# A change to a kernel

A Trainium2 kernel in raw Bass. Each change is traced through the code before it is run; then its result is given, and at the end why.

## The inputs

From the reference program:

~~~python
D_MODEL = 1024
BATCH = 1
SEQ = 512
DEPTH = 1
CHUNK = 64
Q_BLOCK = 128
HEAD_DIM = 64
N_DIFF_HEADS = 4
N_SB_HEADS = 8
DIFF_WIDTH = N_DIFF_HEADS * 2 * HEAD_DIM
SB_WIDTH = N_SB_HEADS * HEAD_DIM
MIX_WIDTH = DIFF_WIDTH + SB_WIDTH
IN_WIDTH = 3 * MIX_WIDTH
D_FF = 4 * D_MODEL
ROPE_THETA = 10000.0
NORM_EPS = 1e-6
N_MOD = 6
DEPTH_2 = 2
N_MIXERS = 2
EXPAND = 2
D_INNER = EXPAND * D_MODEL
CONV_WIDTH = 31
CONV_IN_PROJ = 3 * D_INNER
RET_HEADS = 4
RET_QK_DIM = D_MODEL // RET_HEADS
RET_V_DIM = D_INNER // RET_HEADS
RET_IN_PROJ = 2 * RET_HEADS * RET_QK_DIM + 2 * D_INNER
CHUNK_2 = 128
ROPE_BASE = 10000.0
EPS = 1e-6
N_CONV_LAYERS = (DEPTH_2 + 1) // 2
N_RET_LAYERS = DEPTH_2 // 2
_first_inputs = second_inputs
_narrow_inputs = second_inputs
M_HEADS = 8
M_DQK = 64
M_DV = 128
M_QK = M_HEADS * M_DQK
M_V = M_HEADS * M_DV
M_CONV = 4
S_HEADDIM = 64
S_INNER = D_MODEL
S_HEADS = S_INNER // S_HEADDIM
S_GROUPS = 4
S_STATE = 128
S_CONV = 4
D_FF_3 = 2752
FFN_CONV = 3
def setup_inputs(seed=0):
    out = dict(first_inputs(seed))
    for name, value in second_inputs(seed + 1).items():
        if name != "x":
            out[name + "_2"] = value
    for name, value in third_inputs(seed + 2).items():
        if name != "x":
            out[name + "_3"] = value
    return out
def setup_inputs(seed=0):
    import zlib
    import numpy as np
    out = dict(_drawn_inputs(seed))
    spreads = {}
    factors = {'mix_norm_g': 3.235, 'lambda_q1': 5.858, 'lambda_k2': 8.0, 'diff_subln_g': 4.43}
    for name, (base, spread) in spreads.items():
        noise = np.random.default_rng([zlib.crc32(name.encode()), seed]).standard_normal(out[name].shape)
        drawn = base * np.exp(spread * noise) if base else spread * noise
        out[name] = __import__('jax').numpy.asarray(drawn.astype(out[name].dtype))
    for name, factor in factors.items():
        out[name] = (out[name] * factor).astype(out[name].dtype)
    return out
~~~

## The kernel

This version passes the check below. Parts that the changes do not touch are left out, as marked.

~~~python
import math
from contextlib import ExitStack, contextmanager
import concourse.bass as bass
import numpy as np
from concourse import mybir
F32 = mybir.dt.float32
F32R = mybir.dt.float32r
I32 = mybir.dt.int32
ALU = mybir.AluOpType
ACT = mybir.ActivationFunctionType
AX_X = mybir.AxisListType.X
ds = bass.ds
P = 128
S = 512
NB = S // P
D = 1024
KC = D // P
# ... lines 18 to 32 left out
EXP_AND_LOG = "natural_log_exp_and_others"
def constants():
# ... lines 35 to 44 left out
    sq = {
# ... lines 46 to 70 left out
def _two_pi_parts():
    rest, parts = 2.0 * math.pi, []
# ... lines 73 to 82 left out
def col(st, name, c, rows=P):
# ... lines 84 to 86 left out
def sems(nc, ctx, prefix, names):
    taken = {s.num for s in FINISHED}
    made = []
    for n in names.split():
        s = ctx.enter_context(nc.semaphore(f"{prefix}_{n}"))
        while s.num in taken:
            s = ctx.enter_context(nc.semaphore(f"{prefix}_{n}_instead_of_{s.num}"))
        made.append(s)
    CURRENT.extend(made)
    SEMS_OF.setdefault(id(ctx), []).extend(made)
    return made
class Part:
    def __init__(self, ctx):
        self.ctx, self.programs, self.inner = ctx, {}, []
# ... lines 101 to 110 left out
def meeting(nc, name):
    ctx = ExitStack()
    met, = sems(nc, ctx, name, "met")
# ... lines 114 to 142 left out
        before = meeting(nc, f"{name}{n}")
        for engine in ("sync", "gpsimd"):
# ... lines 145 to 165 left out
def load_parts(nc, st, t):
    ctx = ExitStack()
    (cleared, const_in, rows_in, x_in, turned, params_out, xt_turned, x_out,
     lam_done, c_in, c_act, squares_in, first_rows_in, skip_in) = sems(
# ... lines 170 to 174 left out
    moves, r, st.col0 = [], 0, {}
# ... lines 176 to 178 left out
        st.col0[name] = r
# ... lines 180 to 222 left out
    def _(act):
# ... lines 224 to 233 left out
        for c in range(KC):
            act.wait_ge(xt_turned, c + 1)
            act.activation(st.X[:, c, :], st.PS[:, c % 4, :], ACT.Copy).then_inc(x_out, 1)
# ... lines 237 to 291 left out
    def _(act):
        act.wait_ge(turned, 2)
        act.activation(st.params[:, P:5 * P], st.PS[:, 4, :], ACT.Copy)
        act.activation(st.params[:, 5 * P:n_rows], st.PS[:, 5, 0:tail_rows], ACT.Copy).then_inc(params_out, 1)
# ... lines 296 to 312 left out
def modulation_parts(nc, st, t, c_act, first_turned, norm_sum):
    ctx = ExitStack()
# ... lines 315 to 317 left out
    landed = sems(nc, ctx, "ada", " ".join(f"landed{s}" for s in range(N)))
    free = sems(nc, ctx, "ada", " ".join(f"free{s}" for s in range(N)))
    asked, added, by_pe, later_added, later_summed = sems(
# ... lines 321 to 329 left out
    part, rest, later_v = (Part(c) for c in (ctx, ExitStack(), ExitStack()))
# ... lines 331 to 351 left out
    def _(pe):
        column = lambda n, b: st.PS[:, 6, 2 * n + b:2 * n + b + 1]
        def add_up(k):
            pe.wait_ge(added, k + 1)
# ... lines 356 to 385 left out
    def _(dve):
        dve.wait_ge(c_act, 1)
        for k, n in enumerate(by_dve):
            dve.wait_ge(landed[n % N], 16 * (n // N) + 16)
            accumulate(dve, SLOT(n % N), sums[:, 2 * k, :], sums[:, 2 * k + 1, :])
            dve.drain().then_inc(added, 1)
# ... lines 392 to 399 left out
    @rest.vector
# ... lines 401 to 417 left out
    def sum_later(n0, n1):
        sums_of = Part(ExitStack())
        @sums_of.tensor
        def _(pe):
            pe.wait_ge(later_added, n1)
            for n in range(n0, n1):
                for b in range(2):
                    mm = pe.matmul(st.PS[:, 6, 2 * (first + n) + b:2 * (first + n) + b + 1],
                                   later_sums[:, n, b * P:(b + 1) * P], st.ones[:, 0:1], start=True, stop=True)
# ... lines 427 to 437 left out
    return part, rest, load_later, later_v, later_pe, later_end, first_slot_read
def norm_part(nc, st, name, src, width, eps, gain, shift=None, out=None, split=None, centre=False,
              silu=False, times=None, tmp=None, scratch=None, src_ready=None, banks=(4, 5), banks_free=None):
    ctx = ExitStack()
    n = len(src)
    squared, added, rstd_in, scaled = sems(nc, ctx, name, "squared added rstd scaled")
    total, centred = sems(nc, ctx, name, "total centred") if centre else [None, None]
    silued, timed = sems(nc, ctx, name, "silued timed") if silu else [None] * 2
    hi_in, lo_in = sems(nc, ctx, name, "hi lo") if split else [None, None]
    scratch = st.spare[:, 0:6, :] if scratch is None else scratch
    mean, rstd = (scratch[:, k, :] for k in (4, 5))
    NSQ = 4
    TOTAL, SUMSQ = (st.PS[:, k, :] for k in banks)
    sq = scratch[:, 0:NSQ, :]
# ... lines 452 to 454 left out
    part.out_ready = lambda c: (scaled, c + 1)
    part.ready = lambda k: (lo_in, k + 1)
    @part.tensor
    def _(pe):
        if banks_free:
            pe.wait_ge(*banks_free())
        if centre:
            for c in range(n):
                pe.wait_ge(*src_ready(c))
                mm = pe.matmul(TOTAL, st.ones, src[c], start=(c == 0), stop=(c == n - 1))
            mm.then_inc(total, 1)
        for c in range(n):
            pe.wait_ge(squared, c + 1)
            pe.matmul(SUMSQ, st.ones, sq[:, c % NSQ, :], start=(c == 0), stop=(c == n - 1)).then_inc(added, 1)
    @part.scalar
    def _(act):
        act.drain()
        for c in range(n):
            if centre:
                act.wait_ge(centred, c + 1)
            elif src_ready:
                act.wait_ge(*src_ready(c))
            if c >= NSQ:
                act.wait_ge(added, c - NSQ + 1)
            act.activation(sq[:, c % NSQ, :], src[c], ACT.Square).then_inc(squared, 1)
        act.wait_ge(added, n)
        act.activation(sq[:, 0, :], SUMSQ, ACT.Ln, bias=st.eps_col(eps), scale=1.0 / width)
        act.drain()
        act.activation(rstd, sq[:, 0, :], ACT.Exp, scale=-0.5).then_inc(rstd_in, 1)
        def hi(c):
            if times:
                act.wait_ge(timed, c + 1)
            if shift and not silu and not out:
                act.activation(split[0][c], y[c], ACT.Identity, bias=shift[c]).then_inc(hi_in, 1)
            else:
                act.activation(split[0][c], y[c], ACT.Copy).then_inc(hi_in, 1)
        LAG = 3 if silu else 0
        for c in range(n + LAG):
            if c < n and (silu or split or shift_after):
                act.wait_ge(scaled, c + 1)
# ... lines 495 to 499 left out
            if split and c >= LAG:
                hi(c - LAG)
    @part.vector
    def _(dve):
        dve.drain()
        if centre:
            dve.wait_ge(total, 1)
            dve.tensor_scalar(mean, TOTAL, 1.0 / width, None, ALU.mult)
            dve.drain()
            for c in range(n):
                dve.tensor_tensor(src[c], src[c], mean, ALU.subtract).then_inc(centred, 1)
        dve.wait_ge(rstd_in, 1)
        b_folded = shift and not silu and not out
        def lo(c):
            dve.wait_ge(hi_in, c + 1)
            dve.scalar_tensor_tensor(split[1][c], y[c], shift[c] if b_folded else 0.0,
                                     split[0][c].bitcast(F32), ALU.add, ALU.subtract).then_inc(lo_in, 1)
        MULT, LO = 2, (5 if times else 3)
        dve.drain()
        for c in range(n + LO):
            if c < n:
                dve.scalar_tensor_tensor(y[c], src[c], gain[c], rstd, ALU.mult, ALU.mult).then_inc(scaled, 1)
# ... lines 522 to 524 left out
            if split and c >= LO:
                lo(c - LO)
    return part
def first_norm_parts(nc, st, src, eps, gain, shift, hi, lo, scratch, eps_in):
    ctx = ExitStack()
    squared, added, rstd_in, scaled, hi_in, lo_in = sems(nc, ctx, "n1", "squared added rstd scaled hi lo")
    sums, apply = Part(ctx), Part(ExitStack())
    SUMSQ, rstd = st.PS[:, 5, :], st.PS[:, 5, :]
    y = [st.PS[:, 4, :], st.PS[:, 7, :]]
    def norm_sum(pe, c):
        pe.wait_ge(squared, c + 1)
        pe.matmul(SUMSQ, st.ones, scratch[:, c % 4, :], start=(c == 0), stop=(c == KC - 1)).then_inc(added, 1)
    @sums.scalar
    def _(act):
        act.drain()
        for c in range(KC):
            if c >= 4:
                act.wait_ge(added, c - 3)
            act.activation(scratch[:, c % 4, :], src[c], ACT.Square).then_inc(squared, 1)
        act.wait_ge(added, KC)
        act.wait_ge(*eps_in)
        act.activation(scratch[:, 0, :], SUMSQ, ACT.Ln, bias=st.eps_col(eps), scale=1.0 / D)
        act.drain()
        act.activation(rstd, scratch[:, 0, :], ACT.Exp, scale=-0.5).then_inc(rstd_in, 1)
    @apply.scalar
    def _(act):
        for c in range(KC):
            act.wait_ge(scaled, c + 1)
            act.activation(hi[c], y[c % 2], ACT.Identity, bias=shift[c]).then_inc(hi_in, 1)
    @apply.vector
    def _(dve):
        def low(c):
            dve.wait_ge(hi_in, c + 1)
            dve.scalar_tensor_tensor(lo[c], y[c % 2], shift[c], hi[c].bitcast(F32),
                                     ALU.add, ALU.subtract).then_inc(lo_in, 1)
        dve.wait_ge(rstd_in, 1)
        dve.drain()
        for c in range(KC + 2):
# ... lines 563 to 565 left out
            if c < KC:
                dve.scalar_tensor_tensor(y[c % 2], src[c], gain[c], rstd, ALU.mult, ALU.mult).then_inc(scaled, 1)
    return sums, apply, norm_sum, lambda k: (lo_in, k + 1)
class EarlyNorm:
    def __init__(self, nc, st, name, src_seg, eps, gain, split, shift=None, inner=None, scratch=19):
        self.nc, self.st, self.src, self.eps, self.gain, self.split = nc, st, src_seg, eps, gain, split
        self.shift, self.inner = shift, inner
        self.ctx = ExitStack()
        (self.raw_hi, self.raw_lo, self.squared, self.added, self.total, self.rstd_in, self.made, self.hi_in,
         self.lo_in) = sems(
            nc, self.ctx, name, "raw_hi raw_lo squared added total rstd made hi lo")
        self.shift_total, self.last_total = (1, 2) if shift else (None, 1)
        self.first_made = KC + 1
        if inner:
            self.mixed, self.gained, self.rescaled = sems(nc, self.ctx, name, "mixed gained rescaled")
# ... lines 581 to 585 left out
        self.sq = [[A[:, scratch + 2 + 2 * k + j, :] for j in range(2)] for k in range(n)]
# ... lines 587 to 589 left out
        self.rstd = st.PS[:, 6, :]
        self.scales = [1.0] if not inner else [None, 1.0]
        src_seg.after = self.after_tile
# ... lines 593 to 595 left out
    def ready(self, k):
        return self.lo_in, k + 1
    def halves_of_squares(self, c):
        if c == 0:
            return self.acc
        if c >= 6:
            return [q[c - 6] for q in self.sq]
        return [self.st.PS[:, 4 + c % 2, :]] if not self.inner else [self.st.PS[:, 4 + k, :] for k in range(2)]
    def scalar(self, act):
        st, X = self.st, self.st.X
        def squares(c):
            act.wait_ge(*self.src.result_ready(c))
            if not self.inner and 3 <= c < 6:
                act.wait_ge(self.added, c - 2)
            if self.inner and 2 <= c < 6:
                act.wait_ge(self.added, c - 1)
            for k, out in enumerate(self.halves_of_squares(c)):
                ins = act.activation(out, X[:, c, :], ACT.Square,
                                     scale=self.inner[0][c] if self.inner and k == 0 else D ** -0.5)
            ins.then_inc(self.squared, 1)
        def raw(c):
            act.activation(self.RH[c], X[:, c, :], ACT.Copy, scale=self.gain[c]).then_inc(self.raw_hi, 1)
        act.preload_act_table_set(EXP_AND_LOG)
# ... lines 619 to 625 left out
        act.wait_ge(self.total, self.last_total)
# ... lines 627 to 633 left out
        act.activation(self.rstd, self.acc[0], ACT.Exp, scale=-0.5).then_inc(self.rstd_in, 1)
        act.activation(self.wide, self.acc[0], ACT.Exp, scale=-0.5).then_inc(self.rstd_in, 1)
        if self.inner:
            act.activation(self.inner[2], self.acc[1], ACT.Exp, scale=-0.5).then_inc(self.rstd_in, 1)
        for c in range(8):
            act.wait_ge(self.made, c + 1)
            y = st.PS[:, 4 + c % 2, :]
            if self.shift:
                act.activation(self.split[0][c], y, ACT.Identity, bias=self.shift[c]).then_inc(self.hi_in, 1)
            else:
                act.activation(self.split[0][c], y, ACT.Copy).then_inc(self.hi_in, 1)
        for c in range(8 * bool(self.inner)):
            act.activation(X[:, c, :], X[:, c, :], ACT.Copy, scale=self.inner[3][c]).then_inc(self.gained, 1)
    def raw_low(self, dve, c):
        dve.wait_ge(self.raw_hi, c + 1)
        dve.scalar_tensor_tensor(self.RL[c], self.st.X[:, c, :], self.gain[c], self.RH[c].bitcast(F32),
                                 ALU.mult, ALU.subtract).then_inc(self.raw_lo, 1)
    def after_tile(self, dve, i, p):
        for c in (4 * i + 2 * p, 4 * i + 2 * p + 1):
# ... lines 653 to 655 left out
            if c:
                dve.wait_ge(self.squared, c + 1)
# ... lines 658 to 660 left out
                ins.then_inc(self.added, 1)
    def vector(self, dve):
        st, X = self.st, self.st.X
# ... lines 664 to 666 left out
        if self.inner:
            e = self.inner[1]
            dve.wait_ge(self.total, self.last_total)
            dve.tensor_scalar(self.sq[1][0], self.sums[1], e, None, ALU.add)
            dve.tensor_scalar(self.acc[1], self.sums[1], e, None, ALU.add).then_inc(self.mixed, 1)
            dve.drain()
            dve.scalar_tensor_tensor(self.acc[0], self.sq[1][0], self.eps, self.sums[0],
                                     ALU.mult, ALU.add).then_inc(self.mixed, 1)
        dve.wait_ge(self.rstd_in, 1)
        def low(c):
            dve.wait_ge(self.hi_in, c + 1)
            dve.scalar_tensor_tensor(self.split[1][c], st.PS[:, 4 + c % 2, :], self.shift[c] if self.shift else 0.0,
                                     self.split[0][c].bitcast(F32), ALU.add, ALU.subtract).then_inc(self.lo_in, 1)
        for c in range(9):
            if c >= 2:
                low(c - 2)
                dve.drain()
            if c < 8:
                dve.scalar_tensor_tensor(st.PS[:, 4 + c % 2, :], X[:, c, :], self.gain[c], self.rstd,
                                         ALU.mult, ALU.mult).then_inc(self.made, 1)
        low(7)
    def tensor_shift(self, pe, wh, wl):
        if not self.shift:
            return
        vec, out = self.st.vec, self.st.PS[:, 7, :]
        for b in range(2):
            for k in range(KC):
                for n, w in enumerate((wh, wl)):
                    mm = pe.matmul(out[:, 2 * b:2 * b + 2], w[:, k, b * P:(b + 1) * P], vec[:, k, :],
                                   start=(k == 0 and n == 0), stop=(k == KC - 1 and n == 1))
        mm.then_inc(self.total, 1)
    def tensor_sums(self, pe):
        pe.wait_ge(self.added, 5)
        pe.wait_ge(self.squared, 8)
        for out, a, q in zip(self.sums, self.acc, self.sq):
            for n, x in enumerate((a, q[0], q[1])):
                mm = pe.matmul(out, self.st.ones, x, start=(n == 0), stop=(n == 2))
        mm.then_inc(self.total, 1)
    def take(self, dve, acc):
        st = self.st
        dve.wait_ge(self.rstd_in, 2)
        wide = self.wide.rearrange("p (o n) -> p o n", o=1).to_broadcast([P, 2, S])
        dve.tensor_tensor(self.first, acc, wide, ALU.mult)
        if self.shift:
            dve.wait_ge(self.total, self.shift_total)
            v = st.vec_sum
            dve.tensor_copy(v[:, 0:4], st.PS[:, 7, 0:4])
            dve.drain()
            parts = v[:, 0:4].rearrange("p (b n) -> p b n", n=2)
            dve.tensor_tensor(v[:, 4:6], parts[:, :, 0], parts[:, :, 1], ALU.add)
            dve.drain()
            for b in range(2):
                dve.tensor_scalar(self.first[:, b, :], self.first[:, b, :], v[:, 4 + b:5 + b], None, ALU.add)
# ... lines 720 to 734 stand in the diff
        scratch = st.spare if scratch is None else scratch
        spare = lambda k: scratch[:, k, :]
        bank = lambda k: st.PS[:, k, :]
        self.acc, self.rest, self.rest_sq = spare(0), spare(1), spare(2)
        self.sq = [spare(k) for k in ((3, 4, 5, 6, 12, 13, 14, 15) if pre else range(3, 11))]
        self.own = [spare(7), spare(9), spare(8), spare(9), spare(8), spare(9), spare(10), spare(11)]
        self.TOTAL, self.SUMSQ, self.REST = bank(4), bank(5), bank(7)
        self.pivot = self.offset = bank(6)
        self.square_mean = bank(4)
# ... lines 744 to 750 stand in the diff
        self.part.tensor(self.tensor)
        if split:
            self.beside = lambda pool, i, p: self.second_half(pool) if isinstance(i, int) and (i, p) == (0, 0) else None
        else:
            self.part.gpsimd(self.second_half)
    def ready(self, k):
        return self.lo_in, k + 1
    def after_tile(self, dve, i, p):
        X = self.st.X
        for c in (4 * i + 2 * p, 4 * i + 2 * p + 1):
            if not 1 <= c < self.EARLY:
                continue
            dve.drain()
            if self.pre:
                dve.wait_ge(self.gained, c + 1)
                dve.tensor_tensor(self.own[0], self.own[0], self.own[c], ALU.add)
            dve.tensor_tensor(self.acc, X[:, 0, :] if c == 1 else self.acc, X[:, c, :],
                              ALU.add).then_inc(self.added, 1)
        if (i, p) == (1, 0):
            dve.wait_ge(self.pivot_in, 1)
            for c in range(self.EARLY):
                dve.tensor_tensor(X[:, c, :], X[:, c, :], self.pivot, ALU.subtract).then_inc(self.centred, 1)
    def within_tile(self, pe, i, p, k):
        if (i, p) != (1, 1):
            return
        if k == self.sums_at:
# ... lines 777 to 804 stand in the diff
        if not self.pre:
            act.preload_act_table_set(EXP_AND_LOG)
        def own(c):
            act.wait_ge(*self.src.result_ready(c))
            if 3 <= c < 6:
                act.wait_ge(self.added, c - 2)
            act.activation(self.own[c], X[:, c, :], ACT.Square, scale=self.weight)
            act.drain()
            act.activation(X[:, c, :], X[:, c, :], ACT.Copy, scale=self.pre[0][c]).then_inc(self.gained, 1)
        def square(c):
            act.wait_ge(self.centred, c + 1)
            act.activation(self.sq[c], X[:, c, :], ACT.Square).then_inc(self.squared, 1)
        for c in range(self.EARLY if self.pre else 0):
            own(c)
        act.wait_ge(self.total, 1)
        act.activation(self.pivot, self.TOTAL, ACT.Copy, scale=1.0 / (self.EARLY * P)).then_inc(self.pivot_in, 1)
        for c in range(self.EARLY):
            square(c)
        for c in (6, 7) if self.pre else ():
# ... lines 824 to 829 stand in the diff
        act.activation(self.rstd, self.sq[0], ACT.Exp, scale=-0.5).then_inc(self.rstd_in, 1)
        if not self.split:
            for c in range(KC):
                act.wait_ge(self.scaled, c + 1)
                act.activation(X[:, c, :], X[:, c, :], ACT.Identity, bias=self.bias[c]).then_inc(self.hi_in, 1)
            return
        for c in range(KC):
            act.wait_ge(self.scaled, c + 1)
            act.activation(self.split[0][c], X[:, c, :], ACT.Identity, bias=self.bias[c]).then_inc(self.hi_in, 1)
        for c in range(KC):
            act.wait_ge(self.lo_in, c + 1)
# ... lines 841 to 847 stand in the diff
    def vector(self, dve):
        X = self.st.X
        dve.drain()
        for c in (6, 7):
# ... lines 852 to 868 stand in the diff
        def low(c):
            dve.wait_ge(self.hi_in, c + 1)
            dve.scalar_tensor_tensor(self.split[1][c], X[:, c, :], self.bias[c], self.split[0][c].bitcast(F32),
                                     ALU.add, ALU.subtract).then_inc(self.lo_in, 1)
        LAG = 1
        for c in range(KC + LAG):
            if c < KC:
                if c >= self.HALF:
                    dve.wait_ge(self.taken_off, c - self.HALF + 1)
                dve.scalar_tensor_tensor(X[:, c, :], X[:, c, :], self.gain[c], self.rstd,
                                         ALU.mult, ALU.mult).then_inc(self.scaled, 1)
            if c >= LAG and self.split:
                low(c - LAG)
def vector_halves(st, dve, columns):
    dve.tensor_copy(st.vec[:, :, 0], columns)
    dve.drain()
    dve.tensor_tensor(st.vec[:, :, 1], columns, st.vec[:, :, 0].bitcast(F32), ALU.subtract)
def split_part(nc, st, name, src, hi, lo):
    ctx = ExitStack()
    made, hi_in, lo_in = sems(nc, ctx, name, "made hi lo")
    part = Part(ctx)
    part.ready = lambda k: (lo_in, k + 1)
    @part.scalar
    def _(act):
        act.wait_ge(made, 1)
        for c in range(len(src)):
            act.activation(hi[c], src[c], ACT.Copy).then_inc(hi_in, 1)
    @part.vector
    def _(dve):
        dve.drain().then_inc(made, 1)
        for c in range(len(src)):
            dve.wait_ge(hi_in, c + 1)
            dve.tensor_tensor(lo[c], src[c], hi[c].bitcast(F32), ALU.subtract).then_inc(lo_in, 1)
    return part
class Phase:
    def __init__(self, col0, act=None, dve=None, order=None, takes=None, more=None, act_more=None, halves=None):
        self.col0, self.act, self.dve, self.more, self.act_more = col0, act, dve, more, act_more
        self.halves = halves
        self.order = order or ("act+dve" if act and dve else "act" if act else "dve")
        self.takes = takes
        self.stages = self.order in ("act+dve", "dve+act", "gate")
class Seg:
    def __init__(self, w, rhs, rounds, phases, stride=2 * TW, mode="features", row0=0, rows=D, width=TW, ready=None, pieces=None):
        self.w, self.rhs, self.rounds, self.phases, self.mode = w, rhs, rounds, phases, mode
        self.row0, self.rows, self.stride, self.width, self.ready = row0, rows, stride, width, ready
        self.k_order, self.pieces = None, pieces
        self.made_by = self.beside = self.beside_load = self.after = self.early = self.within = None
        self.among = False
        for p, ph in enumerate(phases):
# ... lines 918 to 965 left out
def weights_sems(nc, name):
    ctx = ExitStack()
    return ctx, sems(nc, ctx, name, "landed0 landed1 acc_free0 acc_free1 split_done multiplied staged posted "
                                    "taken asked made rounded")
def weights_part(st, ctx, weight_sems, steps):
# ... lines 971 to 993 left out
        before = sum((g.base + q) % 2 == slot for q in range(p))
# ... lines 995 to 1005 left out
    def among_products(pe, g, j, ks):
# ... lines 1007 to 1012 left out
        hi, lo = g.rhs
        wh, wl = st.Wh[:, slot], st.Wl[:, slot]
        blocks = [(b, min(P, g.width - b * P)) for b in range(2) if g.width > b * P]
        for k in ks:
            for b, m in blocks:
                for n, (w, x) in enumerate(((wh, hi), (wh, lo), (wl, hi))):
# ... lines 1019 to 1062 left out
    def _(dve):
        def seg(g):
# ... lines 1065 to 1069 left out
            for t, turn, slot, i, p in seg_tiles(dve, g):
# ... lines 1071 to 1082 left out
                if ph.halves:
                    ins.then_inc(made, 1)
                    hi, lo = (h[:, ds(i * 4 + 2 * p, 2), :] for h in ph.halves)
                    dve.wait_ge(rounded, g.made_at(i, p))
                    ins = dve.tensor_tensor(lo, st.stage[:, p, :, :], hi.bitcast(F32), ALU.subtract)
# ... lines 1088 to 1095 left out
    def _(pool):
        pool.nop().then_inc(split_done, SLOTS)
        def seg(g):
            full, rem = divmod(g.rows, P)
            parts = [(P, slice(0, full))] + ([(rem, slice(full, full + 1))] if rem else [])
            for t, turn, slot, i, p in seg_tiles(pool, g, peel=g.beside is not None):
# ... lines 1102 to 1108 left out
                for rows, k0, k1 in [(P, k, min(k + 2, full)) for k in range(0, full, 2)] + \
                        ([(rem, full, full + 1)] if rem else []):
                    k = slice(k0, k1)
                    ins = pool.tensor_tensor(st.Wl[0:rows, slot, k, 0:g.width],
                                             st.raw_slot(slot)[0:rows, k, 0:g.width],
                                             st.Wh[0:rows, slot, k, 0:g.width].bitcast(F32), ALU.subtract)
# ... lines 1115 to 1121 left out
    def _(pe):
        def seg(g):
            parts = kparts(g)
            for t, turn, slot, i, p in seg_tiles(pe, g):
# ... lines 1126 to 1129 left out
                hi, lo = g.rhs
# ... lines 1131 to 1139 left out
                for k, rows, b, m in order:
                    if g.within and b == 0:
                        g.within(pe, i, p, k)
# ... lines 1143 to 1148 left out
                    for n, (w, x) in enumerate(((wh, hi), (wh, lo), (wl, hi))):
# ... lines 1150 to 1152 left out
                        else:
                            out = acc[0:m, b, :]
                            lhs, rhs = w[0:rows, k, b * P:b * P + m], x[0:rows, k, :]
                            if early:
                                rhs = (early.RH if x is hi else early.RL)[k]
# ... lines 1158 to 1162 left out
    def _(act):
        for s in range(SLOTS):
            act.nop().then_inc(freed[s], 1)
        def round_stage(g, ph, i, p):
            act.wait_ge(made, g.made_at(i, p))
            act.activation(ph.halves[0][:, ds(i * 4 + 2 * p, 2), :], st.stage[:, p, :, :],
                           ACT.Copy).then_inc(rounded, 1)
# ... lines 1170 to 1198 left out
def to_chunks(st, c0, func=ACT.Copy, scale=1.0, step=4):
# ... lines 1200 to 1202 left out
def to_tokens(view):
    def act(e, acc, i, p):
        return e.activation(view[:, :, ds(i * (2 * TW) + p * TW, TW)],
                            acc.rearrange("p b (h n) -> p (b h) n", h=2), ACT.Copy)
# ... lines 1207 to 1215 left out
def add_to_x(st, gate=None, x_scale=1.0):
# ... lines 1217 to 1228 left out
def rope_parts(nc, st, t, tables_free, groups=((0, 4, 1), (5, 2, 6), (3, 7))):
    ctx = ExitStack()
    tables_in, rotated, by_sin, done = sems(nc, ctx, "rope", "tables_in rotated by_sin done")
# ... lines 1232 to 1241 left out
    def group(chunks_of):
        part = Part(ExitStack())
        @part.tensor
        def _(pe):
            for c in chunks_of:
# ... lines 1247 to 1249 left out
                pe.matmul(ROTATED(c), st.sq["rot"], st.A[:, c, :], start=True, stop=True).then_inc(rotated, 1)
# ... lines 1251 to 1263 left out
def attention_part(nc, st, rope_done, hi, lo):
    ctx = ExitStack()
    (scored, maxed, exped, weighted, turned, wt_copied, summed, squared, ss_in, rstd_in, head_out) = sems(
        nc, ctx, "diff", "scored maxed exped weighted turned wt_copied summed squared ss rstd head_out")
    z_in, logged, sp_in, joined, suffixed, a_in, pv_done, pair_out, opened, hi_in, lo_in = sems(
        nc, ctx, "stick", "z logged softplus joined suffixed a pv pair_out opened hi lo")
    later_of, first_of = (lambda h: 2 * h + 1), (lambda h: 2 * h + 2)
    DH, SH, scale = DIFF_W // P, 8, 64 ** -0.5
# ... lines 1272 to 1294 left out
    def _(pe):
# ... lines 1296 to 1305 left out
        def turn(n):
# ... lines 1307 to 1310 left out
            if qb == 1 and h:
                pe.wait_ge(rstd_in, h)
# ... lines 1313 to 1315 left out
        def weigh(n):
            h, qb = divmod(n, NB)
            pe.wait_ge(wt_copied, n + 1)
            if qb == 0 and h:
                pe.wait_ge(squared, h)
# ... lines 1321 to 1323 left out
            if qb == NB - 1:
                mm.then_inc(summed, 1)
        def square_sum(h):
            pe.wait_ge(squared, h + 1)
            pe.wait_ge(wt_copied, min(NB * h + NB + 1, last))
            pe.matmul(TURNED, st.ones, SQ, start=True, stop=True).then_inc(ss_in, 1)
# ... lines 1330 to 1402 left out
    def _(act):
# ... lines 1404 to 1429 left out
        def copy_pair(c):
            act.wait_ge(pv_done, 2 * c + 2)
            act.activation(st.A[:, 12 + c, :], S_OUT, ACT.Copy).then_inc(pair_out, 1)
# ... lines 1433 to 1441 left out
        def copy_wt(n):
            act.wait_ge(turned, n + 1)
            w = (n % NB + 1) * P
            act.activation(WT(n)[:, 0:w], TURNED[:, 0:w], ACT.Copy).then_inc(wt_copied, 1)
        def head_square(h):
            act.wait_ge(summed, h + 1)
            act.activation(SQ, D_OUT, ACT.Square)
            act.activation(st.A[:, h, :], D_OUT, ACT.Copy)
            act.drain().then_inc(squared, 1)
        def head_rstd(h):
# ... lines 1452 to 1456 left out
            act.activation(RSTD, LN, ACT.Exp, scale=-0.5).then_inc(rstd_in, 1)
        def high(c):
            if c < DH:
                act.wait_ge(head_out, c + 1)
            act.activation(hi[c], RESULT[c], ACT.Copy).then_inc(hi_in, 1)
# ... lines 1462 to 1490 left out
    def _(dve):
# ... lines 1492 to 1530 left out
        def head_norm(h):
            dve.wait_ge(rstd_in, h + 1)
            dve.scalar_tensor_tensor(st.A[:, h, :], st.A[:, h, :], st.subln, RSTD,
                                     ALU.mult, ALU.mult).then_inc(head_out, 1)
        def low(c):
            dve.wait_ge(hi_in, SPLIT.index(c) + 1)
            dve.tensor_tensor(lo[c], RESULT[c], hi[c].bitcast(F32), ALU.subtract).then_inc(lo_in, 1)
# ... lines 1538 to 1566 left out
def rotary_parts(nc, st, t, memory_free, chunk_ready):
    ctx = ExitStack()
    pos_in, angled, sine = sems(nc, ctx, "rotary", "pos angled sine")
# ... lines 1570 to 1581 left out
        act.activation(half_sin, ang, ACT.Sin, scale=0.5).then_inc(sine, 1)
# ... lines 1583 to 1616 left out
def retention_part(nc, st, t):
    ctx = ExitStack()
    decay_in, scored, decayed, pv_done, copied, squared, added, ss_in, rstd_in, normed = sems(
# ... lines 1620 to 1630 left out
    def _(pe):
# ... lines 1632 to 1647 left out
        def square_sum(h):
            pe.wait_ge(added, 3 * (h + 1))
            if h:
                pe.wait_ge(rstd_in, h)
            pe.matmul(st.PS[:, 6, :], st.ones, SUM(h), start=True, stop=True).then_inc(ss_in, 1)
# ... lines 1653 to 1663 left out
    def _(act):
        act.preload_act_table_set(EXP_AND_LOG)
        def rstd(h):
# ... lines 1667 to 1669 left out
            act.activation(SUM(h), SUM(h), ACT.Exp, scale=-0.5).then_inc(rstd_in, 1)
        for h in range(RET_HEADS):
            if h >= 2:
                act.wait_ge(normed, 4 * (h - 1))
            for e in range(4):
                act.wait_ge(pv_done, NB * h + e + 1)
                if e and 3 * h + e > 2:
                    act.wait_ge(added, 3 * h + e - 2)
                act.activation(SQ(h, e), st.PS[:, 2 + e, :], ACT.Square).then_inc(squared, 1)
                act.activation(O(h, e), st.PS[:, 2 + e, :], ACT.Copy).then_inc(copied, 1)
# ... lines 1680 to 1683 left out
    def _(dve):
# ... lines 1685 to 1692 left out
        def add(h, e):
            dve.wait_ge(squared, NB * h + e + 1)
            dve.tensor_tensor(SUM(h), SUM(h), SQ(h, e), ALU.add)
            dve.drain().then_inc(added, 1)
        def norm(h):
            dve.wait_ge(rstd_in, h + 1)
# ... lines 1699 to 1728 left out
def gates_parts(nc, st, rows_ready):
    ctx = ExitStack()
    biased, logged, scanned, turned, m_ready, floor_in = sems(nc, ctx, "gates", "biased logged scanned turned m floor")
    hs = slice(0, M_HEADS)
    g_i, g_f, t1, t2, F, negM, floor, one = (st.A[hs, c, :] for c in range(24, 32))
    part, rest = Part(ctx), Part(ExitStack())
    @part.vector
    def _(dve):
# ... lines 1737 to 1746 left out
        dve.tensor_tensor(g_i, g_i, F, ALU.subtract).then_inc(scanned, 1)
# ... lines 1748 to 1770 left out
        act.activation(t1, t1, ACT.Exp, scale=-1.0)
# ... lines 1772 to 1774 left out
        act.activation(floor, t2, ACT.Exp, scale=-1.0).then_inc(floor_in, 1)
# ... lines 1776 to 1785 left out
def mlstm_part(nc, st, beside, rows_beside):
    ctx = ExitStack()
    (scored, spread, exped, weighted, pv_done, kept, squared, measured, rstd_in, scaled, turned, head_out) = sems(
# ... lines 1789 to 1804 left out
    def _(pe):
# ... lines 1806 to 1828 left out
        def turn(h):
            pe.wait_ge(scaled, h + 1)
# ... lines 1831 to 1864 left out
    def _(act):
        def squares(h):
            act.wait_ge(kept, h + 1)
            if h >= 2:
                act.wait_ge(squared, h - 1)
# ... lines 1870 to 1872 left out
            ins.then_inc(squared, 1)
        def rstd(g):
# ... lines 1875 to 1877 left out
            act.activation(group(R, g), group(LN, g), ACT.Exp, scale=-0.5).then_inc(rstd_in, 1)
# ... lines 1879 to 1908 left out
    def _(dve):
# ... lines 1910 to 1915 left out
        def measure(g):
            dve.wait_ge(squared, GROUP * (g + 1))
# ... lines 1918 to 1923 left out
        def scale(h):
            dve.wait_ge(rstd_in, h // GROUP + 1)
# ... lines 1926 to 1928 left out
            ins.then_inc(scaled, 1)
# ... lines 1930 to 1962 left out
def steps_parts(nc, st, rows_ready):
    ctx = ExitStack()
    biased, logged, rate_in, dt_in, summed, ended, decayed, turned, free, cols_in = sems(
# ... lines 1966 to 1968 left out
    t1, one, dt, a, total, grown, left = (st.A[hs, c, :] for c in range(1, 8))
    part, rest = Part(ctx), Part(ExitStack())
    rest.cols_in = cols_in
    @part.vector
    def _(dve):
# ... lines 1974 to 1989 left out
        dve.drain().then_inc(summed, 1)
# ... lines 1991 to 2005 left out
    def _(act):
# ... lines 2007 to 2012 left out
        act.activation(t1, t1, ACT.Exp, scale=-1.0)
        act.drain()
        act.activation(t1, t1, ACT.Ln, bias=1.0).then_inc(logged, 1)
        act.wait_ge(summed, 1)
# ... lines 2017 to 2021 left out
    def _(pe):
        pe.wait_ge(dt_in, 1)
        pe.wait_ge(summed, 1)
# ... lines 2025 to 2031 left out
def mamba_inputs_part(nc, st, name, first, x_ready, banks_free):
    ctx = ExitStack()
    turned, scaled = sems(nc, ctx, name, "turned scaled")
# ... lines 2035 to 2047 left out
    def _(dve):
        for c in range(first, first + 4):
            dve.wait_ge(turned, c - first + 1)
            dve.tensor_tensor(XT[:, :, c * P:(c + 1) * P].rearrange("p b (r n) -> p b r n", r=2),
                              st.PS[:, 4 + c % 4, :].rearrange("p (b r n) -> p b r n", b=NB, r=2),
                              dt[:, :, 2 * c:2 * c + 2].unsqueeze(3).to_broadcast([P, NB, 2, 64]),
                              ALU.mult).then_inc(scaled, 1)
    return part
def mamba_parts(nc, st, b_ready, x_done):
    ctx = ExitStack()
    (bt_in, bt_kept, end_in, dec_in, cb_in, kept, xd_in, s_in, state_in, spread, exped, weighted, pv_done, crossed,
     joined, turned, out_in) = sems(
# ... lines 2060 to 2100 left out
    def _(act):
        for b in range(NC):
            act.wait_ge(bt_in, b + 1)
            act.activation(BT[b], st.PS[:, 4 + b, :], ACT.Copy).then_inc(bt_kept, 1)
        act.wait_ge(end_in, 1)
        act.activation(st.spare[:, 9, 192:256], st.PS[:, 7, 0:64], ACT.Copy).then_inc(dec_in, 1)
# ... lines 2107 to 2183 left out
    def _(act):
        act.wait_ge(s_in, 1)
        act.activation(STATE[0], S_NEW, ACT.Copy).then_inc(state_in, 1)
# ... lines 2187 to 2249 left out
def group_norm_parts(nc, st, src, gain, hi, lo, src_ready):
    ctx = ExitStack()
    squared, ss_in, rstd_in, scaled, hi_in, done = sems(nc, ctx, "gn", "squared ss rstd scaled hi done")
# ... lines 2253 to 2256 left out
    def _(act):
        for c in range(8):
            act.wait_ge(*src_ready(c))
            act.activation(SQ(c), src[c], ACT.Square).then_inc(squared, 1)
# ... lines 2261 to 2290 left out
    ctx = ExitStack()
# ... lines 2292 to 2340 left out
def param(st, name, c, m=P):
    return st.params[0:m, ds(c + st.col0[name], 1)]
def conv_tiles(st, w, rhs, n, col0, dst, name, bias, taps, first=0):
# ... lines 2344 to 2352 left out
def conv_module_steps(nc, st, w, rhs, rescale):
    ctx = ExitStack()
    products, half_in, begun, gate_free, pool_done, going, summed = sems(
# ... lines 2356 to 2444 left out
def conv_norm_parts(nc, st, name, src, eps, gain, shift, times, split, conv_in):
    ctx = ExitStack()
    (pivot_in, early_summed, rest_read, rest_summed, centred_p, centred_v, squared, added, var_in, rstd_in, scaled,
     silued, timed, hi_in, lo_in) = sems(
# ... lines 2449 to 2451 left out
    EARLY, BY_POOL, HALF, RING = 10, 10, 8, 5
# ... lines 2453 to 2455 left out
    TOTAL, SUMSQ, REST = st.PS[:, 0, :], st.PS[:, 1, :], st.PS[:, 2, :]
    pivot, logs = st.spare[:, 7, :], st.spare[:, 12, :]
    pivot_v, offset, rstd, square_mean = (st.PS[:, k, :] for k in range(3, 7))
    rest, rest_sq = st.spare[:, 14, :], st.spare[:, 13, :]
# ... lines 2460 to 2464 left out
    def _(pe):
# ... lines 2466 to 2475 left out
        def square(k):
            pe.wait_ge(squared, k + 1)
            pe.matmul(SUMSQ, st.ones, ring[k % RING], start=(k == 0), stop=(k == n - 1)).then_inc(added, 1)
# ... lines 2479 to 2491 left out
    def _(act):
        act.drain()
        act.wait_ge(early_summed, 1)
        act.activation(pivot, TOTAL, ACT.Copy, scale=1.0 / (EARLY * P)).then_inc(pivot_in, 1)
        act.activation(pivot_v, TOTAL, ACT.Copy, scale=1.0 / (EARLY * P)).then_inc(pivot_in, 1)
# ... lines 2497 to 2508 left out
        act.activation(rstd, logs, ACT.Exp, scale=-0.5).then_inc(rstd_in, 1)
# ... lines 2510 to 2512 left out
        def hi(c):
# ... lines 2514 to 2642 left out
def program(nc, t, out):
    ctx = ExitStack()
    st = Store()
# ... lines 2646 to 2649 left out
    with ctx:
        base = -(-nc.sbuf_base // 32) * 32
        st.Bh, st.Bl = sb("Bh", [P, KC, S], F32R), sb("Bl", [P, KC, S], F32R)
        st.spare = nc.alloc_sbuf_tensor_at("spare", [P, 2 * KC, S], F32, offset=base)
        assert nc.sbuf_base >= base + 2 * KC * S * 4
        st.X = sb("X", [P, KC, S])
        early = -(-nc.sbuf_base // 32) * 32
        st.A = sb("A", [P, 32, S])
        st.early = nc.alloc_sbuf_tensor_at("early", [P, 2 * KC, S], F32R, offset=early)
        assert nc.sbuf_base == early + 32 * S * 4
        st.raw = sb("raw", [P, 8, S])
        st.Wh, st.Wl = sb("Wh", [P, SLOTS, KC, TW], F32R), sb("Wl", [P, SLOTS, KC, TW], F32R)
        st.Hh, st.Hl = sb("Hh", [P, KC, S], F32R), sb("Hl", [P, KC, S], F32R)
        st.params = sb("params", [P, 8 * P])
        st.squares = sb("squares", [P, len(CONST_SQ), P])
        st.round_sq = sb("round_sq", [P, 3, P], F32R)
        st.ident_r, st.causal_neg_r, st.strict_neg_r = (st.round_sq[:, k, :] for k in range(3))
        st.small = sb("small", [P, 16])
        st.cols = sb("cols", [P, 128])
        mod = sb("mod", [P, 64])
        st.heads = sb("heads", [16, 8])
        st.skip = sb("skip", [P, 8])
        st.inv_freq = sb("inv_freq", [P, 1])
        misc = sb("misc", [P, 8])
        st.extra = sb("extra", [P, 2, S])
        st.vec = sb("vec", [P, KC, 2], F32R)
        st.vec_sum = sb("vec_sum", [P, 8])
        st.gain_3_4 = sb("gain_3_4", [P, 2 * KC])
        st.PS = ctx.enter_context(nc.psum_tensor("PS", [P, 8, S], F32))
        st.mod, st.gain = mod[:, 0:48], mod[:, 48:64]
        st.neg_lam, st.subln = misc[:, 0:1], misc[:, 1:2]
        st.eps = {1e-6: misc[:, 2:3], 1e-5: misc[:, 3:4], 1e-5 * 1e-6: misc[:, 4:5]}
        st.eps_col = lambda e: st.eps[e]
        st.sq = {n: st.squares[:, k, :] for k, n in enumerate(CONST_SQ)}
        st.ident, st.ones = st.sq["ident"], st.sq["ones"]
        st.raw_slot = lambda s: st.raw[:, 4 * s:4 * s + 4, :].rearrange("p c (h n) -> p (c h) n", h=2)
        st.stage = st.A[:, 28:32, :].rearrange("p (s b) n -> p s b n", s=2)
        A = lambda a, n: chunks(st.A, a, n)
        X = chunks(st.X, 0, KC)
        H, B = (st.Hh, st.Hl), (st.Bh, st.Bl)
        halves = lambda pair: (chunks(pair[0], 0, KC), chunks(pair[1], 0, KC))
        both = (chunks(st.Hh, 0, 8) + chunks(st.Bh, 0, 8), chunks(st.Hl, 0, 8) + chunks(st.Bl, 0, 8))
# ... lines 2692 to 2695 left out
        def first_steps():
# ... lines 2697 to 2706 left out
            sq = tiles(w_in, H, 2, 1536, act=to_chunks(st, 12, scale=0.125))
# ... lines 2708 to 2787 left out
        def third_steps():
# ... lines 2789 to 2793 left out
            def to_parts(e, acc, i, p):
# ... lines 2795 to 2797 left out
                hi = st.Bh[:, ds(i * 4 + 2 * p, 2), :]
# ... lines 2799 to 2810 left out
            norm7_8 = CentredNorm(nc, st, "n78", out1, 1e-5, pcols("in_ln_g_3", 8), pcols("in_ln_b_3", 8), halves(H),
                                  pre=(pcols("final_norm_2", 8), 1e-6))
# ... lines 2813 to 2904 left out
~~~

## The check

Each version is built for the chip and then run in the instruction-level simulator with its race detector on. The run must end, and the outputs must be finite and agree with the reference within bounds. A version can fail by a data race, a semaphore race, a deadlock, NaN or inf, wrong values, a read of memory that it has not written, or a refusal by the build. The simulator fills memory that was never written with NaN and refuses most reads of bytes that still belong to an earlier tile.

## Change 1, to the kernel above

~~~diff
--- before.py
+++ after.py
@@ -720,15 +720,16 @@
         dve.drain().then_inc(self.made, 1)
         return self.first
 class CentredNorm:
-    EARLY, HALF = 6, 4
+    EARLY, HALF, SQUARES = 6, 4, (0, 2, 4, 6, 7)
     def __init__(self, nc, st, name, src_seg, eps, gain, bias, split=None, pre=None, scratch=None):
         self.st, self.src, self.gain, self.bias, self.split, self.pre = st, src_seg, gain, bias, split, pre
         self.eps = eps * pre[1] if pre else eps
         self.ctx = ExitStack()
-        (self.added, self.total, self.pivot_in, self.centred, self.squared, self.rest_summed, self.offset_in,
-         self.summed, self.var_in, self.rstd_in, self.taken_off, self.scaled, self.hi_in, self.lo_in) = sems(
-            nc, self.ctx, name, "added total pivot centred squared rest_summed offset summed var rstd taken_off "
-                                "scaled hi lo")
+        (self.added, self.total, self.pivot_in, self.centred, self.squared, self.paired, self.rest_summed,
+         self.rest_in, self.offset_in, self.rest_sq_in, self.summed, self.var_in, self.rstd_in, self.taken_off,
+         self.scaled, self.hi_in, self.lo_in) = sems(
+            nc, self.ctx, name, "added total pivot centred squared paired rest_summed rest offset rest_sq summed "
+                                "var rstd taken_off scaled hi lo")
         if pre:
             self.gained, = sems(nc, self.ctx, name, "gained")
             self.weight = eps ** 0.5
@@ -744,7 +745,7 @@
         self.rstd = bank(7) if split else spare(11)
         src_seg.after = self.after_tile
         src_seg.within = self.within_tile
-        self.sums_at, self.squares_at, self.squares_within = (5, None, 0) if pre else (3, 7, 3)
+        self.sums_at, self.squares_at, self.squares_within = (5, None, 0) if pre else (3, 7, 1)
         self.part = Part(self.ctx)
         self.part.scalar(self.scalar)
         self.part.vector(self.vector)
@@ -777,28 +778,32 @@
             pe.wait_ge(self.added, self.EARLY - 1)
             pe.matmul(self.TOTAL, self.st.ones, self.acc, start=True, stop=True).then_inc(self.total, 1)
         if k == self.squares_at:
-            for c in range(self.squares_within):
-                self.square(pe, c)
-    def square(self, pe, c):
-        pe.wait_ge(self.squared, c + 1)
-        pe.matmul(self.SUMSQ, self.st.ones, self.sq[c], start=(c == 0 and not self.pre),
+            for n in range(self.squares_within):
+                self.square(pe, n)
+    def square(self, pe, n):
+        c = self.SQUARES[n]
+        if c < self.EARLY:
+            pe.wait_ge(self.paired, n + 1)
+        else:
+            pe.wait_ge(self.squared, c + 1)
+        pe.matmul(self.SUMSQ, self.st.ones, self.sq[c], start=(n == 0 and not self.pre),
                   stop=(c == KC - 1)).then_inc(self.summed, 1)
     def tensor(self, pe):
         X, ones = self.st.X, self.st.ones
         within = self.squares_within if self.src.rows > 7 * P else 0
         if self.pre:
             pe.matmul(self.SUMSQ, ones, self.own[0], start=True, stop=False)
-        for c in range(within, self.EARLY):
-            self.square(pe, c)
+        for n in range(within, 3):
+            self.square(pe, n)
+        for c in (6, 7) if self.pre else ():
+            pe.wait_ge(self.gained, c + 1)
+            pe.matmul(self.SUMSQ, ones, self.own[c], start=False, stop=False)
         for c in (6, 7):
             pe.wait_ge(self.centred, c + 1)
             mm = pe.matmul(self.REST, ones, X[:, c, :], start=(c == 6), stop=(c == 7))
         mm.then_inc(self.rest_summed, 1)
-        if self.pre:
-            for k in (6, 7):
-                pe.matmul(self.SUMSQ, ones, self.own[k], start=False, stop=False)
-        for c in (6, 7):
-            self.square(pe, c)
+        for n in (3, 4):
+            self.square(pe, n)
     def scalar(self, act):
         st, X = self.st, self.st.X
         act.drain()
@@ -824,6 +829,11 @@
             own(c)
         for c in (6, 7):
             square(c)
+        if self.pre:
+            act.preload_act_table_set(EXP_AND_LOG)
+        act.wait_ge(self.rest_summed, 1)
+        act.activation(self.offset, self.REST, ACT.Copy, scale=1.0 / D).then_inc(self.offset_in, 1)
+        act.activation(self.rest_sq, self.REST, ACT.Square, scale=1.0 / D).then_inc(self.rest_sq_in, 1)
         act.wait_ge(self.var_in, 1)
         act.activation(self.sq[0], self.square_mean, ACT.Ln, bias=st.eps_col(self.eps))
         act.drain()
@@ -841,7 +851,10 @@
             act.activation(X[:, c, :], X[:, c, :], ACT.Identity, bias=self.bias[c])
     def second_half(self, pool):
         X = self.st.X
-        pool.wait_ge(self.offset_in, 1)
+        for c in range(0, self.EARLY, 2):
+            pool.wait_ge(self.squared, c + 2)
+            pool.tensor_tensor(self.sq[c], self.sq[c], self.sq[c + 1], ALU.add).then_inc(self.paired, 1)
+        pool.wait_ge(self.rest_in, 1)
         pool.wait_ge(self.squared, KC)
         for c in range(self.HALF, KC):
             pool.tensor_tensor(X[:, c, :], X[:, c, :], self.rest, ALU.subtract).then_inc(self.taken_off, 1)
@@ -852,17 +865,16 @@
             if self.pre:
                 dve.wait_ge(self.gained, c + 1)
             dve.tensor_tensor(X[:, c, :], X[:, c, :], self.pivot, ALU.subtract).then_inc(self.centred, 1)
-        dve.wait_ge(self.rest_summed, 1)
-        dve.tensor_scalar(self.rest, self.REST, 1.0 / D, None, ALU.mult)
-        dve.drain()
-        dve.tensor_tensor(self.rest_sq, self.rest, self.rest, ALU.mult)
-        dve.tensor_copy(self.offset, self.rest).then_inc(self.offset_in, 1)
-        dve.drain()
-        dve.wait_ge(self.summed, KC)
+        dve.wait_ge(self.offset_in, 1)
+        dve.tensor_copy(self.rest, self.offset).then_inc(self.rest_in, 1)
+        dve.wait_ge(self.squared, KC)
+        dve.tensor_tensor(X[:, 0, :], X[:, 0, :], self.offset, ALU.subtract)
+        dve.wait_ge(self.rest_sq_in, 1)
+        dve.wait_ge(self.summed, len(self.SQUARES))
         dve.scalar_tensor_tensor(self.square_mean, self.SUMSQ, 1.0 / D, self.rest_sq, ALU.mult, ALU.max)
         dve.drain()
         dve.tensor_tensor(self.square_mean, self.square_mean, self.rest_sq, ALU.subtract).then_inc(self.var_in, 1)
-        for c in range(self.HALF):
+        for c in range(1, self.HALF):
             dve.tensor_tensor(X[:, c, :], X[:, c, :], self.offset, ALU.subtract)
         dve.wait_ge(self.rstd_in, 1)
         dve.drain()
~~~

### Trace

1. The diff, in order.
 - Class constant `SQUARES = (0, 2, 4, 6, 7)`; semaphores `paired`, `rest_in`, `rest_sq_in` added.
 - `squares_within` goes from 3 to 1 without `pre`.
 - `square(pe, n)` indexes `SQUARES`, waiting on `paired` (n = 0..2) or `squared` (c = 6, 7), into SUMSQ (bank 5).
 - `tensor` runs n = 0..2, then own[6] and own[7] with `gained` waits, then REST (bank 7), then n = 3, 4.
 - `scalar` gains a table preload with `pre`, writes `offset` (bank 6) and `rest_sq` (spare 2) from REST.
 - `second_half` adds sq pairs on the Pool engine and waits on `rest_in`.
 - `vector` copies `offset` to `rest`, subtracts from X[0] early, waits `summed` for 5, and loops c = 1..3 afterwards.

2. Names and arity. The left tuple has added, total, pivot_in, centred, squared, paired, rest_summed, rest_in, offset_in, rest_sq_in, summed, var_in, rstd_in, taken_off, scaled, hi_in, lo_in: 17. The string has added total pivot centred squared paired rest_summed rest offset rest_sq summed var rstd taken_off scaled hi lo: 17, in the same order. The semaphore `rest_in` does not overwrite the buffer `self.rest`. Three more semaphores per norm are needed; the chip has 256, and the total in use cannot be formed from the printed lines.

3. Pair sums. Pool trip c=0 waits `squared` 2, so Act has completed sq[0] and sq[1]; it writes sq[0] and brings `paired` to 1. Trip c=2 waits 4 and gives 2. Trip c=4 waits 6 and gives 3. PE reads sq[0], sq[2], sq[4] at `paired` 1, 2, 3, then sq[6] at `squared` 7 and sq[7] at 8. All eight squares are counted once. In `sq` for `pre`, (3,4,5,6,12..15), and otherwise 3..10, every slot is distinct, so no pair overwrites a square still to be read. Operands are SBUF only, so the ban on PSUM for that engine is respected. Each core works on its own 16 partitions on both sides of the add, so the cross-core staleness described in the Trainium skill's GPSIMD reference does not arise.

4. `summed` count. `square` is called for n = 0 (within the tile, or in `tensor`), 1, 2, 3, 4: five increments. The wait is `len(self.SQUARES)` = 5. If `rows` is at most 7*P, k never reaches 7 and `within` is 0, so n=0 still happens once. With `pre`, `squares_at` is None and `within` is 0. Five in each case.

5. Accumulation flags in bank 5. Without `pre`, n=0 has start=True and c=7 has stop. With `pre`, own[0] starts; the pair sums, own[6], own[7], sq[6], sq[7] follow with start False. REST goes to bank 7 and clears nothing in bank 5. The own matmuls precede `summed` 5 in issue order, and PE matmuls complete in order.

6. Moved reads of own[6] and own[7]. Formerly they sat behind `centred`; now they have `pe.wait_ge(self.gained, c + 1)`, at 7 and 8. In `own(c)`, the Square into own[c] is followed by `act.drain()` and then by the Copy that increments `gained`. The read is thus ordered after the write.

7. Is there a wait cycle in the norm itself? PE waits `paired` 3, Pool waits `squared` 6, Act's first six squares wait `centred` 6, which DVE gives in `after_tile` (1,0) after `pivot_in`; that needs `total`, from PE at k=5 or k=3, before any new wait. Act's own(6), own(7) need the source results; centred 7, 8 need `gained`; REST follows; `rest_summed` lets Act make `offset`. Act's squares 6 and 7 precede that wait in its program, and PE needs them only after REST. The chain is acyclic.

8. Does Pool reach the pair additions in time? Without `split`, `second_half` is Pool's own part and follows the source segment's weight work. With `split` it runs as `beside` at tile (0,0) of a later segment, while PE without `pre` waits for `paired` 1 inside (1,1) at k=7. Should Pool need tile (1,1) multiplied first, this would hang. `split_done` and the two-way `(g.base + q) % 2 == slot` indicate that (0,0) reuses the slot of (1,0), which PE has already finished. Act's tail already needed Pool at this spot through `taken_off` before `scaled` 5, so Pool cannot depend on Act work after the norm. The waits of lines 1102 to 1108 and the wiring of `beside` are left out, so this remains the weakest point, with no printed cycle.

9. Does Act reach square(0), square(1) while PE is inside (1,1)? The old code had PE wait there for `squared` 1, 2, 3, whereas the pair needs 2. Those two squares need `centred` 2, which comes from the (1,0) hook after `pivot_in`. Nothing new on that side.

10. Bank 6 reuse. `pivot` and `offset` share it. Act writes `offset` after `rest_summed` 1, and PE increments that after `centred` 8, the completion of DVE's last pivot read. DVE next reads bank 6 after `offset_in` 1. Meanwhile Act's second activation reads bank 7 and writes SBUF, so the two engines are in different banks. PE is then in bank 5 only. DVE's reads and writes of banks 5 and 4 start after `summed` 5, when PE is finished there.

11. Removed waits. DVE's `rest_summed` wait and two drains go away. `rest_sq` now comes from Act and is guarded by `rest_sq_in`; `rest` has no DVE reader, and Pool reads it after `rest_in`. `square_mean` keeps its drain between the max and the subtraction. The PSUM-to-PSUM `scalar_tensor_tensor` has one PSUM tensor input, SUMSQ; the other is spare 2. Legal.

12. Early X[0]. DVE waits `squared` 8 before changing it, so Act's square(0) has read it. DVE's own earlier write is covered through `centred`, then Act. The later loop is 1..3, so X[0] is adjusted once; Pool takes 4..7. The drain after `rstd_in` precedes the scaling of X[0].

13. Later overwrites. Act's Ln writes sq[0] after `var_in`, which follows `summed` 5, PE's read and Pool's write. `rstd` in bank 7 for `split` is written after Act's own REST reads and a drain. The last Pool read of sq[1], sq[3], sq[5] precedes `paired` 3, hence `var_in`.

14. Arithmetic. offset = REST/D and rest_sq = (REST/D)^2 equal the old quantities; the max against rest_sq keeps the difference non-negative, with eps added in Ln. Pairing fp32 squares alters only rounding. The preload with `pre` comes after the squares and before Ln and Exp, which that set holds.

15. Weighing. No fault is established. The riskiest new access is PE's read of sq[0] inside tile (1,1), closed by `pe.wait_ge(self.paired, n + 1)`; its liveness rests on Pool running one tile ahead, which is partly unseen. The forecast is a pass, with a hang as the main alternative.

Verdict before the run: it passes the check (chance of passing: 83 in 100).

### Result

The version passed the check.

## Why change 1 passed

A near version failed with a data race:

~~~text
PsumBankConflict: PSUM bank conflict (core 0): Activation READ(PS) and the earlier DVE READ(PS) both use PSUM bank 7, partitions 0-31, and nothing orders them: the earlier instruction is DVE instruction #1280 and engine Activation is only synchronized with DVE instructions through #1279.
[cut]
~~~

From that version to this one:

~~~diff
--- before.py
+++ after.py
@@ -833,6 +833,6 @@
             act.preload_act_table_set(EXP_AND_LOG)
         act.wait_ge(self.rest_summed, 1)
+        act.activation(self.offset, self.REST, ACT.Copy, scale=1.0 / D).then_inc(self.offset_in, 1)
         act.activation(self.rest_sq, self.REST, ACT.Square, scale=1.0 / D).then_inc(self.rest_sq_in, 1)
-        act.activation(self.offset, self.REST, ACT.Copy, scale=1.0 / D).then_inc(self.offset_in, 1)
         act.wait_ge(self.var_in, 1)
         act.activation(self.sq[0], self.square_mean, ACT.Ln, bias=st.eps_col(self.eps))
@@ -866,6 +866,8 @@
                 dve.wait_ge(self.gained, c + 1)
             dve.tensor_tensor(X[:, c, :], X[:, c, :], self.pivot, ALU.subtract).then_inc(self.centred, 1)
-        dve.wait_ge(self.rest_summed, 1)
-        dve.tensor_scalar(self.rest, self.REST, 1.0 / D, None, ALU.mult).then_inc(self.rest_in, 1)
+        dve.wait_ge(self.offset_in, 1)
+        dve.tensor_copy(self.rest, self.offset).then_inc(self.rest_in, 1)
+        dve.wait_ge(self.squared, KC)
+        dve.tensor_tensor(X[:, 0, :], X[:, 0, :], self.offset, ALU.subtract)
         dve.wait_ge(self.rest_sq_in, 1)
         dve.wait_ge(self.summed, len(self.SQUARES))
@@ -873,6 +875,5 @@
         dve.drain()
         dve.tensor_tensor(self.square_mean, self.square_mean, self.rest_sq, ALU.subtract).then_inc(self.var_in, 1)
-        dve.wait_ge(self.offset_in, 1)
-        for c in range(self.HALF):
+        for c in range(1, self.HALF):
             dve.tensor_tensor(X[:, c, :], X[:, c, :], self.offset, ALU.subtract)
         dve.wait_ge(self.rstd_in, 1)
~~~

The place that could most easily have broken is bank 7, `REST`. In the near version `dve.wait_ge(self.rest_summed, 1)` led to DVE's `tensor_scalar` on `self.REST`. Act also passed `act.wait_ge(self.rest_summed, 1)` and read `self.REST` twice. Both waits order the readers after PE, but not against each other. The message names exactly that kind of pair: Activation READ and DVE READ of bank 7, partitions 0-31. DVE #1280 is likely the `tensor_scalar`; the message does not say which of Act's two reads it met.

The passing version has DVE read bank 6 instead: `dve.wait_ge(self.offset_in, 1)`, then `dve.tensor_copy(self.rest, self.offset)`. That increment comes with the completion of Act's bank 6 write, which Act now issues first. Act's remaining `rest_sq` activation reads bank 7 while DVE is in bank 6. Act next touches bank 6 or 7 with `self.rstd`, after `var_in`, if at all.

The deciding rule is in the message and in the Trainium skill's PSUM page: two engines must not access one bank and quadrant at once, two reads included.

The new Pool sums also hold: `squared` 2, 4, 6 order their inputs, `paired` 1, 2, 3 order PE's reads, and five `summed` increments meet `len(self.SQUARES)`.

The trace in hindsight. The forecast was right. Step 10 decided it: it places DVE in bank 6 after `offset_in` while "Act's second activation reads bank 7". The near version's message bears on that same separation, though step 15 named PE's read of sq[0] as the riskiest instead.

Step 1's "`tensor` runs n = 0..2" holds only where `within` is 0: the loop is `range(within, 3)`, so with `within` 1 it runs n = 1..2; step 4 counts it properly. Step 2's "the chip has 256" is false: the 256 semaphores are per NeuronCore. The other counts stand: 17 names, three new semaphores, five increments.

Step 8 rested on left-out lines and an inferred slot order. The pass settles that doubt for this build: Pool reached the pair sums without a hang. It also settles step 2's unseen semaphore total.

To carry over. When a change moves work on a PSUM result between Act and DVE, list every reader of that bank and check that an increment orders each pair on different engines, since a shared wait on PE's matmul does not order two readers. Having one engine read a copy in another bank, behind the copier's increment, separates them.
